# A change to a kernel

A Trainium2 kernel in Tile for eight cores. Each change is traced through the code before it is run; then its result is given, and at the end why.

## The inputs

From the reference program:

~~~python
D_MODEL = 1024
BATCH = 1
SEQ = 512
DEPTH = 1
LRU_WIDTH = D_MODEL
LRU_BLOCKS = 8
LRU_BLOCK_W = LRU_WIDTH // LRU_BLOCKS
LRU_CONV = 4
LRU_C = 8.0
HG_EXPAND = 128
HG_HEADS = D_MODEL // HG_EXPAND
HG_KDIM = HG_HEADS * HG_EXPAND
HG_VHEAD = D_MODEL // HG_HEADS
HG_VDIM = HG_HEADS * HG_VHEAD
HG_CHUNK = 32
D_FF = 2816
FFN_CONV = 3
EPS = 1e-6
IN_SPLITS = (LRU_WIDTH, LRU_WIDTH, HG_KDIM, HG_KDIM, HG_VDIM, HG_VDIM, D_MODEL, D_MODEL)
D_IN = LRU_WIDTH * 2 + HG_KDIM * 2 + HG_VDIM * 2 + D_MODEL * 2
kernel_name = "hybrid_rglru_hgrn2_convffn"
_drawn_inputs = setup_float32
def setup_float32(seed: int = 0) -> dict:
    key = jax.random.key(0)
    ks = jax.random.split(key, 24)
    f32 = jnp.float32
    def nrm(k, shape, fan_in):
        return jax.random.normal(k, shape, f32) * (fan_in ** -0.5)
    def gain(k, shape):
        return 1.0 + 0.02 * jax.random.normal(k, shape, f32)
    def bias(k, shape):
        return 0.02 * jax.random.normal(k, shape, f32)
    u = jax.random.uniform(ks[9], (DEPTH, LRU_WIDTH), f32, 0.9, 0.999)
    s = u ** (1.0 / LRU_C)
    lru_lambda = jnp.log(s) - jnp.log1p(-s)
    return {
        "x": jax.random.normal(ks[0], (BATCH, SEQ, D_MODEL), f32),
        "norm_pre_mix": gain(ks[1], (DEPTH, D_MODEL)),
        "w_in": nrm(ks[2], (DEPTH, D_MODEL, D_IN), D_MODEL),
        "conv_a_w": nrm(ks[3], (DEPTH, LRU_CONV, LRU_WIDTH), LRU_CONV),
        "conv_a_b": bias(ks[4], (DEPTH, LRU_WIDTH)),
        "lru_wa": nrm(ks[5], (DEPTH, LRU_BLOCKS, LRU_BLOCK_W, LRU_BLOCK_W), LRU_BLOCK_W),
        "lru_ba": bias(ks[6], (DEPTH, LRU_WIDTH)),
        "lru_wx": nrm(ks[7], (DEPTH, LRU_BLOCKS, LRU_BLOCK_W, LRU_BLOCK_W), LRU_BLOCK_W),
        "lru_bx": bias(ks[8], (DEPTH, LRU_WIDTH)),
        "lru_lambda": lru_lambda,
        "hg_lb_logits": 0.1 * jax.random.normal(ks[10], (DEPTH + 1, HG_KDIM), f32),
        "hg_norm_g": gain(ks[11], (DEPTH, HG_VDIM)),
        "w_branch_a": nrm(ks[12], (DEPTH, LRU_WIDTH, D_MODEL), LRU_WIDTH),
        "w_branch_b": nrm(ks[13], (DEPTH, HG_VDIM, D_MODEL), HG_VDIM),
        "w_out": nrm(ks[14], (DEPTH, D_MODEL, D_MODEL), D_MODEL),
        "norm_post_mix": gain(ks[15], (DEPTH, D_MODEL)),
        "norm_pre_ffn": gain(ks[16], (DEPTH, D_MODEL)),
        "w_up": nrm(ks[17], (DEPTH, D_MODEL, 2 * D_FF), D_MODEL),
        "conv_f_w": nrm(ks[18], (DEPTH, FFN_CONV, 2 * D_FF), FFN_CONV),
        "conv_f_b": bias(ks[19], (DEPTH, 2 * D_FF)),
        "w_down": nrm(ks[20], (DEPTH, D_FF, D_MODEL), D_FF),
        "norm_post_ffn": gain(ks[21], (DEPTH, D_MODEL)),
    }
def setup_float32(seed=0):
    import zlib
    import numpy as np
    out = dict(_drawn_inputs(seed))
    spreads = {}
    factors = {'lru_ba': 64.0,
     'lru_bx': 44.114,
     'hg_norm_g': 4.029,
     'norm_post_mix': 3.454,
     'norm_pre_ffn': 3.422,
     'conv_f_b': 3.471,
     'norm_post_ffn': 16.291}
    for name, (base, spread) in spreads.items():
        noise = np.random.default_rng([zlib.crc32(name.encode()), seed]).standard_normal(out[name].shape)
        drawn = base * np.exp(spread * noise) if base else spread * noise
        out[name] = __import__('jax').numpy.asarray(drawn.astype(out[name].dtype))
    for name, factor in factors.items():
        out[name] = (out[name] * factor).astype(out[name].dtype)
    return out
def setup_inputs():
    return {k: jnp.asarray(v).astype(jnp.bfloat16) for k, v in setup_float32(0).items()}
~~~

## The kernel

This version passes the check below.

~~~python
import math
from concourse import mybir
import concourse.bass as bass
BF = mybir.dt.bfloat16
F32 = mybir.dt.float32
A = mybir.ActivationFunctionType
ALU = mybir.AluOpType
ET = mybir.EngineType
EPS = 1e-6
G8 = [list(range(8))]
FF = 2816
FC = FF // 8
AXES = ("core_a", "core_b", "hbm")
def input_shard_spec():
    return {
        "conv_a_w": (None, None, AXES),
        "conv_a_b": (None, AXES),
        "lru_wa": (None, AXES, None, None),
        "lru_ba": (None, AXES),
        "lru_wx": (None, AXES, None, None),
        "lru_bx": (None, AXES),
        "lru_lambda": (None, AXES),
        "hg_lb_logits": (None, AXES),
        "hg_norm_g": (None, AXES),
        "w_branch_a": (None, None, AXES),
    }
def kernel(tc, ins, outs):
    nc = tc.nc
    out = outs[0]
    with tc.sbuf_pool(name="sb", bufs=1) as sb, tc.psum_pool(name="psA", bufs=3) as pA, tc.psum_pool(
        name="psB", bufs=5
    ) as pB, tc.sbuf_pool(name="rg", bufs=15) as rg, tc.sbuf_pool(name="rb", bufs=12) as rb_:
        pid = nc.sync.partition_id()
        with tc.manual_schedule(engines={ET.PE, ET.Activation, ET.DVE, ET.Pool, ET.SP}):
            _body(nc, tc, ins, out, sb, rg, rb_, pA, pB, pid)
def _body(nc, tc, ins, out, sb, rg, rb_, pA, pB, pid):
    act, dve, pool, pe, sp = nc.scalar, nc.vector, nc.gpsimd, nc.tensor, nc.sync
    def S(name, shape, dt=F32, tag=None):
        if tag is None and dt == F32 and math.prod(shape[1:]) == 512:
            return rg.tile(shape, dt, name=name, tag="ring")
        if tag is None and dt == BF and math.prod(shape[1:]) == 512 and name not in ("ones", "att_sb", "kT0", "kT1"):
            return rb_.tile(shape, dt, name=name, tag="ringb")
        if tag is None:
            return sb.tile(shape, dt, name=name)
        return sb.tile(shape, dt, name=name, tag=tag)
    def PA(name, shape, dt=F32):
        return pA.tile(shape, dt, name=name, tag="A")
    def PB(name, shape, dt=F32):
        return pB.tile(shape, dt, name=name, tag="B")
    x = ins["x"][0]
    xt = S("xt", [128, 4, 1024], BF, tag="xt")
    pr = S("pr", [11, 128], BF)
    dve.memset(pr[:], 0.0)
    prgx = S("prgx", [8, 128], BF)
    act.dma_start(out=prgx[:], in_=ins["norm_pre_mix"][0].rearrange("(k p) -> k p", p=128))
    act.dma_start(out=pr[0:4, :], in_=ins["conv_a_w"][0])
    act.dma_start(out=pr[4:5, :], in_=ins["conv_a_b"][:, :])
    act.dma_start(out=pr[5:6, :], in_=ins["lru_ba"][:, :])
    act.preload_act_table_set("natural_log_exp_and_others")
    xv = x.rearrange("(i p) c -> p i c", p=128)
    for h in range(2):
        sp.dma_start(out=xt[:, :, h * 512 : h * 512 + 512], in_=xv[:, :, h * 512 : h * 512 + 512])
    w_in = ins["w_in"][0]
    wga = S("wga", [128, 8, 8, 128], BF, tag="wgt")
    wg = {g: wga[:, g] for g in range(8)}
    chain = []
    def dep(d, on, why):
        tc.add_manual_dep(
            d.ins, on.ins.name,
            mybir.DependencyInfo(mybir.DependencyClass.Sync, mybir.DependencyReason.DATA), reason=why,
        )
    def paced(dma, depth, gate=None):
        chain.append(dma)
        if depth and len(chain) > depth:
            dep(dma, chain[-1 - depth], "pace")
        if gate is not None:
            dep(dma, gate, "gate")
        return dma
    def load_w(g, h0=0, h1=8):
        paced(sp.dma_start(
            out=wg[g][:, h0:h1],
            in_=w_in[h0 * 128 : h1 * 128, bass.ds(pid * 128 + g * 1024, 128)].rearrange("(k p) c -> p k c", p=128),
        ), 0)
    load_w(0, 0, 4)
    load_w(0, 4, 8)
    load_w(3)
    lwa = S("lwa", [128, 128], BF)
    lwx = S("lwx", [128, 128], BF)
    load_w(2)
    sp.dma_start(out=lwa[:], in_=ins["lru_wa"][0, 0])
    sp.dma_start(out=lwx[:], in_=ins["lru_wx"][0, 0])
    for g in (4, 1, 5, 6, 7):
        load_w(g)
    w_a = S("w_a", [128, 8, 128], BF)
    sp.dma_start(out=w_a[:], in_=ins["w_branch_a"][0].rearrange("(k p) c -> p k c", p=128))
    xm = S("xm", [64, 1024], BF)
    sp.dma_start(out=xm[:], in_=x[bass.ds(pid * 64, 64), :])
    prc = S("prc", [8, FC], BF)
    cfw = ins["conv_f_w"][0].rearrange("t (v c) -> t v c", v=2)
    for t in range(3):
        sp.dma_start(out=prc[t * 2 : t * 2 + 2], in_=cfw[t, :, bass.ds(pid * FC, FC)])
    cfb = ins["conv_f_b"][0].rearrange("(v c) -> v c", v=2)
    sp.dma_start(out=prc[6:8], in_=cfb[:, bass.ds(pid * FC, FC)])
    w_b = S("w_b", [128, 8, 1024], BF, tag="wb")
    w_o = S("w_o", [128, 8, 1024], BF)
    for h in range(8):
        paced(sp.dma_start(out=w_b[:, h], in_=ins["w_branch_b"][0, h * 128 : h * 128 + 128]), 5)
    w_ov = ins["w_out"][0].rearrange("(k p) c -> p k c", p=128)
    def load_wo(h0, h1, gate=None):
        for h in range(h0, h1):
            k, c = slice(h % 4 * 2, h % 4 * 2 + 2), slice(h // 4 * 512, h // 4 * 512 + 512)
            paced(sp.dma_start(out=w_o[:, k, c], in_=w_ov[:, k, c]), 5, gate)
            gate = None
    load_wo(0, 2)
    w_up = S("w_up", [128, 8, 2, FC], BF, tag="wgt")
    def load_up(v, gate=None):
        for h in range(2):
            paced(sp.dma_start(
                out=w_up[:, h * 4 : h * 4 + 4, v],
                in_=ins["w_up"][0, h * 512 : h * 512 + 512, bass.ds(pid * FC + v * FF, FC)].rearrange(
                    "(k p) c -> p k c", p=128
                ),
            ), 4, gate)
            gate = None
    w_d = [S(f"w_d{j}", [128, 8, 1024], BF, tag="wb" if j == 0 else None) for j in range(3)]
    wdv = ins["w_down"][0].rearrange("(r q) c -> q r c", q=FC)
    FT = [(0, 128), (128, 128), (256, 96)]
    def load_wd(js, gate=None, h0=0, h1=4):
        for j in js:
            o, n = FT[j]
            for h in range(h0, h1):
                paced(
                    sp.dma_start(out=w_d[j][0:n, h * 2 : h * 2 + 2], in_=wdv[o : o + n, h * 2 : h * 2 + 2, :]), 3, gate
                )
                gate = None
    ident = S("ident", [128, 128], BF)
    pool.memset(ident[:], 1.0)
    pool.affine_select(
        out=ident[:], in_=ident[:], pattern=[[1, 128]], compare_op=ALU.is_equal, fill=0.0, base=0, channel_multiplier=-1
    )
    for dst, n in (
        (pr[6:7, :], ins["lru_bx"][:, :]), (pr[7:8, :], ins["lru_lambda"][:, :]), (pr[8:10, :], ins["hg_lb_logits"][:, :]),
        (pr[10:11, :], ins["hg_norm_g"][:, :]),
    ):
        pool.dma_start(out=dst, in_=n)
    pr2 = S("pr2", [24, 128], BF)
    for i, n in enumerate(("norm_post_mix", "norm_pre_ffn", "norm_post_ffn")):
        pool.dma_start(out=pr2[i * 8 : i * 8 + 8, :], in_=ins[n][0].rearrange("(k p) -> k p", p=128))
    idf = S("idf", [128, 128])
    ones = S("ones", [128, 512], BF)
    dve.memset(ones[:], 1.0)
    cst = S("cst", [128, 4])
    dve.memset(cst[:, 0:1], EPS)
    dve.memset(cst[:, 1:2], 1e-18)
    dve.memset(cst[:, 2:3], math.log(0.5))
    eps_b, tiny_b, lnh_b = cst[:, 0:1], cst[:, 1:2], cst[:, 2:3]
    dve.tensor_copy(idf[:], ident[:])
    att_sb = S("att_sb", [128, 512], BF)
    mask = S("mask", [128, 128], BF)
    pool.memset(mask[:], 1.0)
    pool.affine_select(
        out=mask[:], in_=mask[:], pattern=[[1, 128]], compare_op=ALU.is_ge, fill=0.0, base=0, channel_multiplier=-1
    )
    pool.memset(mask[0:64, 64:128], 0.0)
    pool.memset(att_sb[:], 0.0)
    kT = S("kT0", [128, 4, 128], BF)
    vz = [S(f"vz{e}", [128, 4, 128], BF, tag=f"vz{e}") for e in range(2)]
    for e in range(2):
        pool.memset(vz[e][(1 - e) * 64 : (2 - e) * 64], 0.0)
    xaz = S("xaz", [128, 515], BF)
    pool.memset(xaz[:, 0:3], 0.0)
    yaR = [S(f"yaR{h}", [128, 8, 256], BF) for h in range(2)]
    zaR = S("zaR", [128, 8, 64], BF, tag="zaR")
    sbR = S("sbR", [128, 8, 64], BF, tag="sbR")
    ybR = S("ybR", [128, 8, 64], BF, tag="ybR")
    h2R = [S(f"h2R{h}", [128, 8, 256], BF) for h in range(2)]
    yRs = [S(f"yR{j}", [128, 8, 64], BF, tag=f"yR{j}") for j in range(3)]
    finR = S("finR", [64, 8, 1024], BF)
    warm = PA("warm", [128, 512])
    for i in range(6):
        pe.matmul(warm[:], lhsT=ones[:, 0:128], rhs=ones[:], start=True, stop=True)
    outs_ = [yaR[0][:], yaR[1][:], zaR[:], sbR[:], ybR[:], h2R[0][:], h2R[1][:], yRs[0][:], yRs[1][:], yRs[2][0:96], finR[:]]
    col = tc.collective(replica_groups=G8, shared_outs=outs_, sems=11)
    cc = col.__enter__()
    cs = cc.sems
    a2a_pat = dict(rearrange="R p S t -> S p R t")
    ag_pat = dict(repeat="R p f -> S p R f")
    def send_a2a(dst, src, sem):
        cc.remote_dma_broadcast_einops(dst, src, remote_sem=cs[sem], **a2a_pat)
        cc.wait_inc(cs[sem], 16, acquire=[dst])
    def send_ag(dst, src, sem):
        cc.remote_dma_broadcast_einops(dst, src, remote_sem=cs[sem], **ag_pat)
        cc.wait_inc(cs[sem], 16, acquire=[dst])
    ss = S("ss", [128, 2, 4])
    sr = S("sr", [128, 4])
    junk = S("junk", [128, 512], BF)
    junk2 = S("junk2", [128, 512], BF)
    rst = S("rst", [128, 4])
    xT = S("xT", [128, 8, 512], BF, tag="xT")
    xTp = [PB(f"xTp{c}", [128, 2, 512], BF) for c in range(4)]
    prm = S("prm", [128, 11])
    gx = S("prg", [128, 8])
    prgp = PA("prgp", [128, 8], BF)
    prp = PA("prp", [128, 11], BF)
    pe.transpose(prgp[:], prgx[:], ident[0:8, 0:8])
    dve.tensor_copy(gx[:], prgp[:])
    def square(h, i, eng):
        sl = xt[:, i, h * 512 : h * 512 + 512]
        if eng is act:
            act.activation(junk[:], sl, A.Square, accum_out=ss[:, h, i : i + 1])
        else:
            dve.scalar_tensor_tensor(
                out=junk2[:], in0=sl, scalar=1.0, in1=sl, op0=ALU.mult, op1=ALU.mult, accum_out=ss[:, h, i : i + 1]
            )
    sp_ = S("sp_", [128, 12])
    for h in range(2):
        for k in range(h * 4, h * 4 + 4):
            for i in range(4):
                pe.transpose(
                    xTp[k // 2][:, k % 2, i * 128 : (i + 1) * 128], xt[:, i, k * 128 : (k + 1) * 128], ident[:]
                )
        if h == 1:
            pe.transpose(prp[:], pr[:], ident[0:11, 0:11])
        for k in range(h * 4, h * 4 + 4):
            if k == 6:
                dve.tensor_copy(prm[:], prp[:])
            dve.tensor_scalar(
                out=xT[:, k], in0=xTp[k // 2][:, k % 2], scalar1=gx[:, k : k + 1], scalar2=None, op0=ALU.mult
            )
        for i in range(4):
            square(h, i, act if (h, i) != (1, 3) else dve)
    dve.tensor_tensor(out=sr[:], in0=ss[:, 0], in1=ss[:, 1], op=ALU.add)
    act.activation(sr[:], sr[:], A.Ln, scale=1.0 / 1024, bias=eps_b)
    act.activation(rst[:], sr[:], A.Exp, scale=-0.5)
    xas = S("xas", [128, 512])
    def proj(name, w, mids=(), src=None):
        p = PA(name, [128, 512])
        mids = dict(mids)
        for k in range(8):
            pe.matmul(p[:], lhsT=w[:, k], rhs=(xT if src is None else src)[:, k], start=k == 0, stop=k == 7)
            if k in mids:
                mids[k]()
        return p
    xa = proj("xa", wg[0])
    act.activation(xas[:], xa[:], A.Copy)
    act.activation(sp_[:, 0:1], prm[:, 7:8], A.Abs)
    act.activation(sp_[:, 1:2], sp_[:, 0:1], A.Exp, scale=-1.0)
    act.activation(sp_[:, 2:3], sp_[:, 1:2], A.Ln, bias=1.0)
    act.preload_act_table_set("exp_and_others")
    cd = S("cd", [128, 4, 128], BF, tag="cd")
    for j in range(4):
        pool.tensor_scalar(out=cd[:, j], in0=ident[:], scalar1=prm[:, j : j + 1], scalar2=1.0, op0=ALU.mult, op1=ALU.mult)
    dve.tensor_scalar(out=sp_[:, 3:4], in0=prm[:, 7:8], scalar1=-1.0, scalar2=0.0, op0=ALU.mult, op1=ALU.max)
    dve.tensor_tensor(out=sp_[:, 6:7], in0=prm[:, 8:9], in1=prm[:, 9:10], op=ALU.subtract)
    dve.tensor_scalar(out=sp_[:, 10:12], in0=prm[:, 5:7], scalar1=0.5, scalar2=None, op0=ALU.mult)
    hgn = S("hgn", [128, 1])
    dve.tensor_scalar(out=hgn[:], in0=prm[:, 10:11], scalar1=0.5, scalar2=None, op0=ALU.mult)
    dve.tensor_tensor(out=sp_[:, 3:4], in0=sp_[:, 3:4], in1=sp_[:, 2:3], op=ALU.add)
    dve.tensor_scalar(out=sp_[:, 4:5], in0=sp_[:, 3:4], scalar1=-4.0, scalar2=None, op0=ALU.mult)
    dve.tensor_scalar(out=sp_[:, 5:6], in0=sp_[:, 3:4], scalar1=4.0, scalar2=None, op0=ALU.mult)
    sc2, nsc2 = sp_[:, 4:5], sp_[:, 5:6]
    act.activation(sp_[:, 6:7], sp_[:, 6:7], A.Tanh, scale=0.5)
    rbp = PB("rbp", [128, 4, 128])
    def rbp_mm():
        for i in range(4):
            pe.matmul(
                rbp[:, i], lhsT=rst[:, i : i + 1].to_broadcast([128, 128]), rhs=idf[:], start=True, stop=True,
                skip_group_check=True,
            )
    fz = proj("fz", wg[3], {4: rbp_mm})
    rbx = S("rbx", [128, 512], tag="rbx")
    rbpf = rbp[:].rearrange("p a b -> p (a b)")
    dve.tensor_tensor(out=xaz[:, 3:515], in0=xas[:], in1=rbpf, op=ALU.mult)
    dve.tensor_copy(rbx[:], rbpf)
    fzz = S("fzz", [128, 512])
    dve.tensor_tensor(out=fzz[:], in0=fz[:], in1=rbx[:], op=ALU.mult)
    rbb = S("rbb", [128, 512], BF, tag="rbb")
    act.activation(rbb[:], rbx[:], A.Copy)
    thf = S("thf", [128, 512])
    dve.tensor_scalar(out=sp_[:, 7:8], in0=sp_[:, 6:7], scalar1=-0.25, scalar2=0.25, op0=ALU.mult, op1=ALU.add)
    dve.tensor_scalar(out=sp_[:, 8:9], in0=sp_[:, 7:8], scalar1=-1.0, scalar2=None, op0=ALU.mult)
    dve.tensor_scalar(out=sp_[:, 9:10], in0=sp_[:, 7:8], scalar1=-1.0, scalar2=1.0, op0=ALU.mult, op1=ALU.add)
    Bc, nBc, Ac = sp_[:, 7:8], sp_[:, 8:9], sp_[:, 9:10]
    xcp = PB("xcp", [128, 512])
    for j in range(4):
        pe.matmul(xcp[:], lhsT=cd[:, j], rhs=xaz[:, j : j + 512], start=j == 0, stop=j == 3)
    rp = PB("rp", [128, 512])
    ip = PB("ip", [128, 512])
    xcb = S("xcb", [128, 512], BF)
    xTn = S("xTn", [128, 8, 512], BF, tag="xt")
    def xn(eng, k):
        eng.tensor_tensor(out=xTn[:, k], in0=xT[:, k], in1=rbb[:], op=ALU.mult)
    xn(dve, 0)
    act.activation(xcb[:], xcp[:], A.Identity, bias=prm[:, 4:5])
    act.activation(thf[:], fzz[:], A.Tanh, scale=0.5)
    def ri_mm():
        pe.matmul(rp[:], lhsT=lwa[:], rhs=xcb[:], start=True, stop=True)
        pe.matmul(ip[:], lhsT=lwx[:], rhs=xcb[:], start=True, stop=True)
    q = proj("q", wg[2], {4: ri_mm})
    thr = S("thr", [128, 512])
    act.activation(thr[:], rp[:], A.Tanh, scale=0.5, bias=sp_[:, 10:11])
    a = S("a", [128, 512])
    act.activation(a[:], thr[:], A.Exp, scale=sc2, bias=sc2)
    thi = S("thi", [128, 512])
    act.activation(thi[:], ip[:], A.Tanh, scale=0.5, bias=sp_[:, 11:12])
    T = S("T", [128, 512])
    act.activation(T[:], thr[:], A.Tanh, scale=nsc2, bias=nsc2)
    act.preload_act_table_set("natural_log_exp_and_others")
    f = S("f", [128, 512])
    dve.tensor_scalar(out=f[:], in0=thf[:], scalar1=Bc, scalar2=Ac, op0=ALU.mult, op1=ALU.add)
    for k in range(1, 5):
        xn(dve, k)
    kk = S("kk", [128, 512])
    a2 = S("a2", [128, 512])
    xn(pool, 5)
    pool.tensor_scalar(out=kk[:], in0=thf[:], scalar1=nBc, scalar2=Bc, op0=ALU.mult, op1=ALU.add)
    xn(pool, 6)
    pool.tensor_tensor(out=a2[:], in0=a[:], in1=a[:], op=ALU.mult)
    xn(pool, 7)
    qz = S("qz", [128, 512])
    dve.tensor_tensor(out=qz[:], in0=q[:], in1=rbx[:], op=ALU.mult)
    uu = S("uu", [128, 512])
    dve.scalar_tensor_tensor(out=uu[:], in0=thi[:], scalar=1.0, in1=xcb[:], op0=ALU.add, op1=ALU.mult)
    dve.scalar_tensor_tensor(out=a2[:], in0=a2[:], scalar=1.0, in1=T[:], op0=ALU.add, op1=ALU.mult)
    lf = S("lf", [128, 512])
    th = [slice(0, 256), slice(256, 512)]
    for c in th:
        act.activation(lf[:, c], f[:, c], A.Ln)
    act.activation(a2[:], a2[:], A.Ln, bias=tiny_b)
    act.activation(a2[:], a2[:], A.Exp, scale=0.5, bias=lnh_b)
    pool.tensor_tensor(out=uu[:], in0=uu[:], in1=a2[:], op=ALU.mult)
    v = PA("v", [128, 4, 128])
    for i in range(4):
        for k in range(8):
            pe.matmul(
                v[:, i], lhsT=xT[:, k, i * 128 : (i + 1) * 128], rhs=wg[4][:, k],
                start=(i == 0 and k == 0), stop=(i == 3 and k == 7), skip_group_check=True,
            )
    vt = S("vt", [128, 4, 128], BF)
    dve.tensor_tensor(out=vt[:], in0=v[:], in1=rst[:].unsqueeze(2).to_broadcast([128, 4, 128]), op=ALU.mult)
    for e in range(2):
        pool.tensor_copy(vz[e][e * 64 : e * 64 + 64], vt[e * 64 : e * 64 + 64])
    Gc = S("Gc", [128, 8, 64])
    Gf = Gc[:].rearrange("p a b -> p (a b)")
    for c in th:
        dve.tensor_tensor_scan(
            out=Gf[:, c], data0=ones[:, c], data1=lf[:, c], initial=0.0 if c.start == 0 else Gf[:, 255:256],
            op0=ALU.mult, op1=ALU.add,
        )
    gd = S("gd", [128, 8, 64])
    for h in range(2):
        n = slice(h * 4, h * 4 + 4)
        dve.tensor_tensor(
            out=gd[:, n], in0=Gc[:, n], in1=Gc[:, n, 31:32].to_broadcast([128, 4, 64]), op=ALU.subtract
        )
    Ad = S("Ad", [128, 7])
    An = S("An", [128, 8])
    dve.memset(An[:, 7:8], 0.0)
    dve.tensor_tensor(out=Ad[:], in0=Gc[:, 1:8, 31], in1=Gc[:, 0:7, 31], op=ALU.subtract)
    Fi = S("Fi", [128, 512])
    Fq = S("Fq", [128, 512])
    gdf = gd[:].rearrange("p a b -> p (a b)")
    for c in th:
        act.activation(Fi[:, c], gdf[:, c], A.Exp, scale=-1.0)
    act.activation(Fq[:], gdf, A.Exp)
    act.activation(An[:, 0:7], Ad[:], A.Exp)
    act.preload_act_table_set("gelu_apprx_tanh_and_others")
    AnE = S("AnE", [128, 64, 8], tag="AnE")
    pool.tensor_copy(AnE[:], An[:].unsqueeze(1).to_broadcast([128, 64, 8]))
    ga = proj("ga", wg[1], src=xTn)
    og = proj("og", wg[5], src=xTn)
    ktb = S("ktb", [128, 512], BF)
    for c in th:
        dve.tensor_tensor(out=ktb[:, c], in0=kk[:, c], in1=Fi[:, c], op=ALU.mult)
    qtb = S("qtb", [128, 512], BF)
    dve.tensor_tensor(out=qtb[:], in0=qz[:], in1=Fq[:], op=ALU.mult)
    kTp = PB("kTp", [128, 4, 128], BF)
    att = PB("att", [128, 4, 128])
    dS = [PB(f"dS{h}", [128, 64, 8]) for h in range(2)]
    def kT_mm():
        for i in range(4):
            pe.transpose(kTp[:, i], ktb[:, i * 128 : (i + 1) * 128], ident[:])
        dve.tensor_copy(kT[:], kTp[:])
    def att_mm():
        for i in range(4):
            c = slice(i * 128, (i + 1) * 128)
            pe.matmul(att[:, i], lhsT=ktb[:, c], rhs=qtb[:, c], start=True, stop=True, skip_group_check=True)
    def dS_mm():
        for h in range(2):
            for n in range(8):
                i, e = n // 2, n % 2
                pe.matmul(
                    dS[h][:, :, n], lhsT=kT[:, i], rhs=vz[e][:, i, h * 64 : h * 64 + 64], start=True, stop=True,
                    skip_group_check=True,
                )
    gA = proj("gA", wg[6], {0: kT_mm, 2: att_mm, 4: dS_mm}, src=xTn)
    attv = att_sb[:].rearrange("p (a b) -> p a b", a=4)
    act.activation(attv, att[:], A.Copy)
    pool.affine_select(
        out=attv, in_=attv, pattern=[[0, 4], [1, 128]], compare_op=ALU.is_ge, fill=0.0, base=0, channel_multiplier=-1
    )
    pool.memset(attv[0:64, :, 64:128], 0.0)
    gel = S("gel", [128, 512], BF)
    act.activation(gel[:], ga[:], A.Gelu_apprx_tanh)
    tho = S("tho", [128, 512])
    act.activation(tho[:], og[:], A.Tanh, scale=0.5)
    thA = S("thA", [128, 512])
    act.activation(thA[:], gA[:], A.Tanh, scale=0.5)
    act.preload_act_table_set("natural_log_exp_and_others")
    hh = S("hh", [128, 512], BF)
    dve.tensor_tensor_scan(out=hh[:], data0=a[:], data1=uu[:], initial=0.0, op0=ALU.mult, op1=ALU.add)
    U = S("U", [128, 128, 8], BF)
    ya = [S(f"ya{h}", [128, 256], BF) for h in range(2)]
    for h in range(2):
        dve.tensor_tensor_scan(
            out=U[:, h * 64 : h * 64 + 64].rearrange("p e n -> p (e n)"),
            data0=dS[h][:].rearrange("p e n -> p (e n)"),
            data1=AnE[:].rearrange("p e n -> p (e n)"),
            initial=0.0, op0=ALU.add, op1=ALU.mult,
        )
        if h == 0:
            for j in range(2):
                c = slice(j * 256, j * 256 + 256)
                gate = dve.tensor_tensor(out=ya[j][:], in0=hh[:, c], in1=gel[:, c], op=ALU.mult)
                send_ag(yaR[j][:], ya[j][:], 0 if j == 0 else 10)
    load_wo(2, 5, gate)
    dve.scalar_tensor_tensor(out=tho[:], in0=tho[:], scalar=1.0, in1=og[:], op0=ALU.add, op1=ALU.mult)
    oT = PB("oT", [128, 512])
    sq = S("sq", [128, 512], BF)
    yn = S("yn", [128, 512])
    ssb = PB("ssb", [128, 512])
    def oT_mm():
        for i in range(4):
            pe.matmul(
                oT[:, i * 128 : (i + 1) * 128], lhsT=vt[:, i], rhs=att_sb[:, i * 128 : (i + 1) * 128],
                start=i == 0, stop=False, skip_group_check=True,
            )
        for n in range(1, 8):
            pe.matmul(
                oT[:, n * 64 : (n + 1) * 64], lhsT=U[:, :, n - 1], rhs=qtb[:, n * 64 : (n + 1) * 64],
                start=False, stop=n == 7, skip_group_check=True,
            )
        for c in th:
            act.activation(sq[:, c], oT[:, c], A.Square)
        dve.scalar_tensor_tensor(out=yn[:], in0=oT[:], scalar=hgn[:], in1=tho[:], op0=ALU.mult, op1=ALU.mult)
    def ssb_mm():
        for c in th:
            pe.matmul(
                ssb[:, c], lhsT=ones[:, 0:128], rhs=sq[:, c], start=c.start == 0, stop=c.start > 0, skip_group_check=True
            )
    gB = proj("gB", wg[7], {3: oT_mm, 6: ssb_mm}, src=xTn)
    rb = S("rb", [128, 512])
    xmp = PB("xmp", [128, 8, 64], BF)
    for k in range(8):
        pe.transpose(xmp[:, k], xm[:, k * 128 : (k + 1) * 128], ident[0:64, 0:64])
    pr2p = PB("pr2p", [128, 24], BF)
    pe.transpose(pr2p[:], pr2[:], ident[0:24, 0:24])
    prcp = PB("prcp", [128, 3, 8], BF)
    for j, (o, n) in enumerate(FT):
        pe.transpose(prcp[0:n, j], prc[:, o : o + n], ident[0:8, 0:8])
    pmc = S("pmc", [128, 3, 8])
    dve.tensor_copy(pmc[:, 0:2], prcp[:, 0:2])
    dve.tensor_copy(pmc[0:96, 2], prcp[0:96, 2])
    pm2 = S("pm2", [128, 24])
    dve.tensor_copy(pm2[:], pr2p[:])
    for c in th:
        act.activation(rb[:, c], ssb[:, c], A.Ln, scale=1.0 / 128, bias=eps_b)
    yb = S("yb", [128, 512], BF)
    for c in th:
        act.activation(rb[:, c], rb[:, c], A.Exp, scale=-0.5)
        dve.tensor_tensor(out=yb[:, c], in0=yn[:, c], in1=rb[:, c], op=ALU.mult)
    act.preload_act_table_set("exp_and_others")
    thB = S("thB", [128, 512], BF)
    act.activation(thB[:], gB[:], A.Tanh, scale=0.5)
    act.preload_act_table_set("natural_log_exp_and_others")
    send_a2a(ybR[:], yb[:].rearrange("p (s t) -> p s t", s=8), 3)
    send_a2a(sbR[:], thB[:].rearrange("p (s t) -> p s t", s=8), 1)
    zap = PA("zap", [128, 512])
    def zap_mm(h):
        for k in range(8):
            pe.matmul(
                zap[:, h * 256 : h * 256 + 256], lhsT=w_a[:, k], rhs=yaR[h][:, k], start=(h == 0 and k == 0),
                stop=(h == 1 and k == 7), skip_group_check=True,
            )
    def filler(n, name):
        p = PA(name, [128, 512])
        for i in range(n):
            pe.matmul(p[:], lhsT=ones[:, 0:128], rhs=ones[:], start=True, stop=True)
    zap_mm(0)
    zap_mm(1)
    xmT = S("xmT", [128, 8, 64], tag="xmT")
    act.activation(xmT[:], xmp[:], A.Copy)
    g1b = pm2[:, 0:8].unsqueeze(2).to_broadcast([128, 8, 64])
    g2b = pm2[:, 8:16].unsqueeze(2).to_broadcast([128, 8, 64])
    xmb = S("xmb", [128, 8, 64], BF)
    act.activation(xmb[:], xmp[:], A.Copy)
    zaG = S("zaG", [128, 512], BF)
    gate = dve.scalar_tensor_tensor(out=zaG[:], in0=thA[:], scalar=1.0, in1=zap[:], op0=ALU.add, op1=ALU.mult)
    send_a2a(zaR[:], zaG[:].rearrange("p (s t) -> p s t", s=8), 2)
    load_wo(5, 8, gate)
    load_up(0)
    load_up(1)
    load_wd([1], h1=1)
    def mm64(name, w, rhs):
        ps = [PB(name + "ab"[c], [128, 4, 64]) for c in range(2)]
        for c in range(2):
            for k in range(8):
                for m in range(4):
                    mm = c * 4 + m
                    pe.matmul(
                        ps[c][:, m], lhsT=w[:, k, mm * 128 : (mm + 1) * 128], rhs=rhs[:, k],
                        start=(k == 0 and m == 0), stop=(k == 7 and m == 3), skip_group_check=True,
                    )
        return ps
    zb = mm64("zb", w_b, ybR)
    mx2 = S("mx2", [128, 8, 64])
    mxb = S("mxb", [128, 8, 64], BF)
    hs = [slice(0, 4), slice(4, 8)]
    for c in hs:
        dve.scalar_tensor_tensor(
            out=mx2[:, c], in0=sbR[:, c], scalar=1.0, in1=zb[c.start // 4][:], op0=ALU.add, op1=ALU.mult
        )
        dve.tensor_tensor(out=mxb[:, c], in0=mx2[:, c], in1=zaR[:, c], op=ALU.add)
    o2 = mm64("o2", w_o, mxb)
    osq = S("osq", [128, 8, 64], BF)
    og1 = S("og1", [128, 8, 64], BF)
    for c in hs:
        act.activation(osq[:, c], o2[c.start // 4][:], A.Square)
        dve.tensor_tensor(out=og1[:, c], in0=o2[c.start // 4][:], in1=g1b[:, c], op=ALU.mult)
    def colsum(name, src):
        p = PB(name, [128, 64])
        for m in range(8):
            pe.matmul(p[:], lhsT=ones[:, 0:128], rhs=src[:, m], start=m == 0, stop=m == 7)
        return p
    p0 = colsum("p0", osq)
    r1 = S("r1", [128, 64])
    r1b = S("r1b", [128, 64], BF)
    act.activation(r1[:], p0[:], A.Ln, scale=0.25 / 1024, bias=eps_b)
    act.activation(r1b[:], r1[:], A.Exp, scale=-0.5, bias=lnh_b)
    act.activation(r1[:], r1[:], A.Exp, scale=-0.5, bias=lnh_b)
    xb = S("xb", [128, 8, 64], BF)
    xsq = S("xsq", [128, 8, 64], BF)
    for c in hs:
        dve.tensor_tensor(out=xb[:, c], in0=og1[:, c], in1=r1b[:].unsqueeze(1).to_broadcast([128, 4, 64]), op=ALU.mult)
    for c in hs:
        dve.tensor_tensor(out=xb[:, c], in0=xb[:, c], in1=xmb[:, c], op=ALU.add)
        if c.start == 0:
            act.activation(xsq[:, c], xb[:, c], A.Square)
        else:
            dve.tensor_tensor(out=xsq[:, c], in0=xb[:, c], in1=xb[:, c], op=ALU.mult)
    filler(4, "fill0")
    p1 = colsum("p1", xsq)
    filler(10, "fill1")
    r2 = S("r2", [128, 64])
    r2b = S("r2b", [128, 64], BF)
    act.activation(r2[:], p1[:], A.Ln, scale=1.0 / 1024, bias=eps_b)
    act.activation(r2b[:], r2[:], A.Exp, scale=-0.5)
    xg = S("xg", [128, 8, 64], BF)
    for c in hs:
        dve.tensor_tensor(out=xg[:, c], in0=xb[:, c], in1=g2b[:, c], op=ALU.mult)
    act.preload_act_table_set("gelu_apprx_tanh_and_others")
    for h in range(2):
        h2 = S(f"h2{h}", [128, 4, 64], BF)
        gate = dve.tensor_tensor(
            out=h2[:], in0=xg[:, h * 4 : h * 4 + 4], in1=r2b[:].unsqueeze(1).to_broadcast([128, 4, 64]), op=ALU.mult
        )
        send_ag(h2R[h][:], h2[:].rearrange("p k t -> p (k t)"), 4 + h)
    load_wd([0], gate)
    load_wd([1], h0=1)
    load_wd([2])
    x1 = S("x1", [128, 8, 64], tag="x1")
    pool.tensor_tensor(out=x1[:], in0=og1[:], in1=r1[:].unsqueeze(1).to_broadcast([128, 8, 64]), op=ALU.mult)
    pool.tensor_tensor(out=x1[:], in0=x1[:], in1=xmT[:], op=ALU.add)
    hv = [h2R[h][:].rearrange("p r (k t) -> p r k t", k=4) for h in range(2)]
    cv = {}
    def up_mm(p, v_, j, h):
        o, n = FT[j]
        for k in range(4):
            pe.matmul(
                p[0:n], lhsT=w_up[:, h * 4 + k, v_, o : o + n], rhs=hv[h][:, :, k, :],
                start=h == 0 and k == 0, stop=h == 1 and k == 3,
            )
    def conv3(p, v_, j):
        n = FT[j][1]
        c = S(f"c{j}{v_}", [128, 512])
        act.activation(c[0:n], p[0:n], A.Identity, scale=pmc[0:n, j, 4 + v_ : 5 + v_], bias=pmc[0:n, j, 6 + v_ : 7 + v_])
        for t in (1, 0):
            s = 2 - t
            dve.scalar_tensor_tensor(
                out=c[0:n, s:], in0=p[0:n, : 512 - s], scalar=pmc[0:n, j, t * 2 + v_ : t * 2 + v_ + 1], in1=c[0:n, s:],
                op0=ALU.mult, op1=ALU.add,
            )
        cv[v_, j] = c
    def gelu(j):
        c, n = cv[0, j], FT[j][1]
        act.activation(c[0:n], c[0:n], A.Gelu_apprx_tanh)
    for j, (o, n) in enumerate(FT):
        ps = [(PA if (j, v_) in ((0, 0), (0, 1), (1, 0)) else PB)(f"up{j}{v_}", [128, 512]) for v_ in range(2)]
        for v_, h in [(v_, h) for h in range(2) for v_ in range(2)] if j == 0 else [(v_, h) for v_ in range(2) for h in range(2)]:
            up_mm(ps[v_], v_, j, h)
        conv3(ps[0], 0, j)
        conv3(ps[1], 1, j)
        gelu(j)
        y = S(f"y{j}", [128, 8, 64], BF)
        yf = y[:].rearrange("p a b -> p (a b)")
        dve.tensor_tensor(out=yf[0:n], in0=cv[0, j][0:n], in1=cv[1, j][0:n], op=ALU.mult)
        send_a2a(yRs[j][0:n], y[0:n], 6 + j)
    act.preload_act_table_set("natural_log_exp_and_others")
    o3 = PB("o3", [128, 8, 64])
    for j, (o, n) in enumerate(FT):
        for r in range(8):
            for m in range(8):
                pe.matmul(
                    o3[:, m], lhsT=w_d[j][0:n, r, m * 128 : (m + 1) * 128], rhs=yRs[j][0:n, r],
                    start=(j == 0 and r == 0 and m == 0), stop=(j == 2 and r == 7 and m == 7), skip_group_check=True,
                )
    def rms64(name, src):
        sq_ = S(name + "sq", [128, 8, 64], BF)
        act.activation(sq_[:], src[:], A.Square)
        p = PB(name + "p", [128, 64])
        for m in range(8):
            pe.matmul(p[:], lhsT=ones[:, 0:128], rhs=sq_[:, m], start=m == 0, stop=m == 7)
        r = S(name + "r", [128, 64])
        act.activation(r[:], p[:], A.Ln, scale=1.0 / 1024, bias=eps_b)
        act.activation(r[:], r[:], A.Exp, scale=-0.5)
        return r
    r3 = rms64("r3", o3)
    og3 = S("og3", [128, 8, 64])
    dve.tensor_tensor(
        out=og3[:], in0=o3[:], in1=pm2[:, 16:24].unsqueeze(2).to_broadcast([128, 8, 64]), op=ALU.mult
    )
    dve.tensor_tensor(out=og3[:], in0=og3[:], in1=r3[:].unsqueeze(1).to_broadcast([128, 8, 64]), op=ALU.mult)
    x2 = S("x2", [128, 8, 64], BF)
    dve.tensor_tensor(out=x2[:], in0=og3[:], in1=x1[:], op=ALU.add)
    fp = PB("fp", [64, 1024], BF)
    for k in range(8):
        pe.transpose(fp[:, k * 128 : (k + 1) * 128], x2[:, k], ident[:])
    fin = S("fin", [64, 1024], BF)
    dve.tensor_copy(fin[:], fp[:])
    cc.remote_dma_broadcast_einops(finR[:], fin[:], remote_sem=cs[9], **ag_pat)
    cc.wait_inc(cs[9], 16, acquire=[finR[:]])
    col.__exit__(None, None, None)
    sp.dma_start(out=out[0].rearrange("(r p) c -> p r c", p=64), in_=finR[:])
~~~

## The check

Each version is built for the chip and then run in the instruction-level simulator with its race detector on. The run must end, and the outputs must be finite and agree with the reference within bounds. A version can fail by a data race, a semaphore race, a deadlock, NaN or inf, wrong values, a read of memory that it has not written, or a refusal by the build. The simulator fills memory that was never written with NaN and refuses most reads of bytes that still belong to an earlier tile. Tile gives a tile its slot at its first write; tiles of one tag take their slots in the order in which the code first writes them, while other ready work may be reordered; a deadlock over slots is found when the kernel is built. The race detector takes semaphore waits and drains, with what follows from them, as order. Queue order serves between TensorE's matmuls and transposes, except in the row-tile case below; on another engine it does not order a compute instruction's write after an earlier compute instruction's read, whatever the distance. It also counts as data races, when nothing orders them, two engines on one PSUM bank and 32-partition quadrant, reads included; two matmuls from different row tiles of one tiling mode into one bank and quadrant; and two Pool instructions in which different Q7 cores both read or both write the same 16 partitions, the cores being counted from each operand's start partition. A wait on an engine's compute instruction covers its earlier compute instructions. Most reads of SBUF or PSUM bytes last written under another tensor's name are refused, padding included.

## Change 1, to the kernel above

~~~diff
--- before.py
+++ after.py
@@ -1,6 +1,7 @@
 import math
 from concourse import mybir
 import concourse.bass as bass
+from concourse.libnrt import PhysicalAddress, get_dma_mask_from_physical, logical_to_physical_core_id
 BF = mybir.dt.bfloat16
 F32 = mybir.dt.float32
 A = mybir.ActivationFunctionType
@@ -175,12 +176,12 @@
     ybR = S("ybR", [128, 8, 64], BF, tag="ybR")
     h2R = [S(f"h2R{h}", [128, 8, 256], BF) for h in range(2)]
     yRs = [S(f"yR{j}", [128, 8, 64], BF, tag=f"yR{j}") for j in range(3)]
-    finR = S("finR", [64, 8, 1024], BF)
+    finR = [S(f"finR{h}", [64, 8, 512], BF) for h in range(2)]
     warm = PA("warm", [128, 512])
     for i in range(6):
         pe.matmul(warm[:], lhsT=ones[:, 0:128], rhs=ones[:], start=True, stop=True)
-    outs_ = [yaR[0][:], yaR[1][:], zaR[:], sbR[:], ybR[:], h2R[0][:], h2R[1][:], yRs[0][:], yRs[1][:], yRs[2][0:96], finR[:]]
-    col = tc.collective(replica_groups=G8, shared_outs=outs_, sems=11)
+    outs_ = [yaR[0][:], yaR[1][:], zaR[:], sbR[:], ybR[:], h2R[0][:], h2R[1][:], yRs[0][:], yRs[1][:], yRs[2][0:96], finR[0][:], finR[1][:]]
+    col = tc.collective(replica_groups=G8, shared_outs=outs_, sems=12)
     cc = col.__enter__()
     cs = cc.sems
     a2a_pat = dict(rearrange="R p S t -> S p R t")
@@ -488,8 +489,6 @@
             pe.matmul(p[:], lhsT=ones[:, 0:128], rhs=ones[:], start=True, stop=True)
     zap_mm(0)
     zap_mm(1)
-    xmT = S("xmT", [128, 8, 64], tag="xmT")
-    act.activation(xmT[:], xmp[:], A.Copy)
     g1b = pm2[:, 0:8].unsqueeze(2).to_broadcast([128, 8, 64])
     g2b = pm2[:, 8:16].unsqueeze(2).to_broadcast([128, 8, 64])
     xmb = S("xmb", [128, 8, 64], BF)
@@ -537,7 +536,6 @@
     r1b = S("r1b", [128, 64], BF)
     act.activation(r1[:], p0[:], A.Ln, scale=0.25 / 1024, bias=eps_b)
     act.activation(r1b[:], r1[:], A.Exp, scale=-0.5, bias=lnh_b)
-    act.activation(r1[:], r1[:], A.Exp, scale=-0.5, bias=lnh_b)
     xb = S("xb", [128, 8, 64], BF)
     xsq = S("xsq", [128, 8, 64], BF)
     for c in hs:
@@ -550,11 +548,24 @@
             dve.tensor_tensor(out=xsq[:, c], in0=xb[:, c], in1=xb[:, c], op=ALU.mult)
     filler(4, "fill0")
     p1 = colsum("p1", xsq)
-    filler(10, "fill1")
+    def tok_stats(name, src):
+        p = PB(name, [64, 1])
+        for m in range(8):
+            pe.matmul(p[:], lhsT=src[:, m], rhs=ones[:, 0:1], start=m == 0, stop=m == 7)
+        return p
+    p0t = tok_stats("p0t", osq)
+    ogT = PB("ogT", [64, 1024], BF)
+    for k in range(8):
+        pe.transpose(ogT[:, k * 128 : (k + 1) * 128], og1[:, k], ident[:])
+    filler(8, "fill1")
+    r1t = S("r1t", [64, 1])
+    x1 = S("x1", [64, 1024], tag="x1")
     r2 = S("r2", [128, 64])
     r2b = S("r2b", [128, 64], BF)
     act.activation(r2[:], p1[:], A.Ln, scale=1.0 / 1024, bias=eps_b)
     act.activation(r2b[:], r2[:], A.Exp, scale=-0.5)
+    act.activation(r1t[:], p0t[:], A.Ln, scale=0.25 / 1024, bias=eps_b[0:64])
+    act.activation(r1t[:], r1t[:], A.Exp, scale=-0.5, bias=lnh_b[0:64])
     xg = S("xg", [128, 8, 64], BF)
     for c in hs:
         dve.tensor_tensor(out=xg[:, c], in0=xb[:, c], in1=g2b[:, c], op=ALU.mult)
@@ -568,9 +579,11 @@
     load_wd([0], gate)
     load_wd([1], h0=1)
     load_wd([2])
-    x1 = S("x1", [128, 8, 64], tag="x1")
-    pool.tensor_tensor(out=x1[:], in0=og1[:], in1=r1[:].unsqueeze(1).to_broadcast([128, 8, 64]), op=ALU.mult)
-    pool.tensor_tensor(out=x1[:], in0=x1[:], in1=xmT[:], op=ALU.add)
+    for h in range(2):
+        c = slice(h * 512, h * 512 + 512)
+        dve.scalar_tensor_tensor(
+            out=x1[:, c], in0=ogT[:, c], scalar=r1t[:], in1=xm[:, c], op0=ALU.mult, op1=ALU.add
+        )
     hv = [h2R[h][:].rearrange("p r (k t) -> p r k t", k=4) for h in range(2)]
     cv = {}
     def up_mm(p, v_, j, h):
@@ -606,38 +619,62 @@
         dve.tensor_tensor(out=yf[0:n], in0=cv[0, j][0:n], in1=cv[1, j][0:n], op=ALU.mult)
         send_a2a(yRs[j][0:n], y[0:n], 6 + j)
     act.preload_act_table_set("natural_log_exp_and_others")
-    o3 = PB("o3", [128, 8, 64])
-    for j, (o, n) in enumerate(FT):
-        for r in range(8):
-            for m in range(8):
-                pe.matmul(
-                    o3[:, m], lhsT=w_d[j][0:n, r, m * 128 : (m + 1) * 128], rhs=yRs[j][0:n, r],
-                    start=(j == 0 and r == 0 and m == 0), stop=(j == 2 and r == 7 and m == 7), skip_group_check=True,
-                )
-    def rms64(name, src):
-        sq_ = S(name + "sq", [128, 8, 64], BF)
-        act.activation(sq_[:], src[:], A.Square)
-        p = PB(name + "p", [128, 64])
-        for m in range(8):
-            pe.matmul(p[:], lhsT=ones[:, 0:128], rhs=sq_[:, m], start=m == 0, stop=m == 7)
-        r = S(name + "r", [128, 64])
-        act.activation(r[:], p[:], A.Ln, scale=1.0 / 1024, bias=eps_b)
-        act.activation(r[:], r[:], A.Exp, scale=-0.5)
-        return r
-    r3 = rms64("r3", o3)
-    og3 = S("og3", [128, 8, 64])
-    dve.tensor_tensor(
-        out=og3[:], in0=o3[:], in1=pm2[:, 16:24].unsqueeze(2).to_broadcast([128, 8, 64]), op=ALU.mult
-    )
-    dve.tensor_tensor(out=og3[:], in0=og3[:], in1=r3[:].unsqueeze(1).to_broadcast([128, 8, 64]), op=ALU.mult)
-    x2 = S("x2", [128, 8, 64], BF)
-    dve.tensor_tensor(out=x2[:], in0=og3[:], in1=x1[:], op=ALU.add)
-    fp = PB("fp", [64, 1024], BF)
-    for k in range(8):
-        pe.transpose(fp[:, k * 128 : (k + 1) * 128], x2[:, k], ident[:])
-    fin = S("fin", [64, 1024], BF)
-    dve.tensor_copy(fin[:], fp[:])
-    cc.remote_dma_broadcast_einops(finR[:], fin[:], remote_sem=cs[9], **ag_pat)
-    cc.wait_inc(cs[9], 16, acquire=[finR[:]])
+    o3 = [PB(f"o3{h}", [128, 4, 64]) for h in range(2)]
+    def down(j, r, c):
+        n = FT[j][1]
+        for m in range(4):
+            mm = c * 4 + m
+            pe.matmul(
+                o3[c][:, m], lhsT=w_d[j][0:n, r, mm * 128 : (mm + 1) * 128], rhs=yRs[j][0:n, r],
+                start=(j == 0 and r == 0 and m == 0), stop=(j == 2 and r == 7 and m == 3), skip_group_check=True,
+            )
+    for j in range(3):
+        for r in range(8 if j < 2 else 6):
+            for c in range(2):
+                down(j, r, c)
+    for c in range(2):
+        for r in range(6, 8):
+            down(2, r, c)
+    g3b = pm2[:, 16:24].unsqueeze(2).to_broadcast([128, 8, 64])
+    sq3 = S("sq3", [128, 8, 64], BF)
+    og3 = S("og3", [128, 8, 64], BF)
+    for c in hs:
+        act.activation(sq3[:, c], o3[c.start // 4][:], A.Square)
+        dve.tensor_tensor(out=og3[:, c], in0=o3[c.start // 4][:], in1=g3b[:, c], op=ALU.mult)
+    o3T = [PB(f"o3T{h}", [64, 512], BF) for h in range(2)]
+    def o3_tr(h):
+        for k in range(4):
+            pe.transpose(o3T[h][:, k * 128 : (k + 1) * 128], og3[:, h * 4 + k], ident[:])
+    p3 = tok_stats("p3", sq3)
+    o3_tr(0)
+    o3_tr(1)
+    r3 = S("r3", [64, 1])
+    act.activation(r3[:], p3[:], A.Ln, scale=1.0 / 1024, bias=eps_b[0:64])
+    act.activation(r3[:], r3[:], A.Exp, scale=-0.5)
+    fin = [S(f"fin{h}", [64, 512], BF, tag=f"fin{h}") for h in range(2)]
+    for h in range(2):
+        c = slice(h * 512, h * 512 + 512)
+        dve.scalar_tensor_tensor(
+            out=fin[h][:], in0=o3T[h][:], scalar=r3[:], in1=x1[:, c], op0=ALU.mult, op1=ALU.add
+        )
+    ov = out[0].rearrange("(r p) c -> p r c", p=64)
+    for arm in tc.SwitchCoreId([ET.Pool, ET.SP]):
+        node = arm.node_id_4
+        rank = arm.logical % 8
+        first = arm.logical - rank
+        dst = logical_to_physical_core_id(first, node, trn_type="TRN2")
+        pa = PhysicalAddress.from_phys(dst)
+        mask = get_dma_mask_from_physical(arm.pa.phys, dst)
+        for h in range(2):
+            cc.remote_dma(
+                finR[h][:, rank], fin[h][:], remote_sem=cs[9 + 2 * h], pid=pa.pnc, routing_id=pa.rid, dma_engine_mask=mask
+            )
+        if rank == 0:
+            total = sum(
+                bin(get_dma_mask_from_physical(logical_to_physical_core_id(first + i, node, trn_type="TRN2"), dst)).count("1")
+                for i in range(8)
+            )
+            for h in range(2):
+                cc.wait_inc(cs[9 + 2 * h], total, acquire=[finR[h][:]])
+                sp.dma_start(out=ov[:, :, h * 512 : h * 512 + 512], in_=finR[h][:])
     col.__exit__(None, None, None)
-    sp.dma_start(out=out[0].rearrange("(r p) c -> p r c", p=64), in_=finR[:])
~~~

### Trace

1. The hunks in order.
   - Import of three address helpers.
   - `finR` becomes two tiles `[64, 8, 512]`. `shared_outs` grows to 12 entries and `sems` goes from 11 to 12.
   - `xmT` and its ACT copy are removed, as is the in-place ACT Exp of `r1`.
   - `tok_stats` is added, with `p0t` [64,1] and `ogT` [64,1024] BF on tag B. `fill1` shrinks from 10 to 8. `r1t` and `x1` [64,1024] F32 are new, with two ACT lines on `r1t`.
   - The two Pool lines that made `x1` become two DVE lines.
   - The tail is replaced: `o3` in two banks, `sq3`/`og3` in tag ringb, `p3`, `o3T` x2, `r3`, `fin` x2, then `SwitchCoreId` arms with `remote_dma`, `wait_inc` and the output DMA.

2. Values of the new `x1`. The old one was `og1*r1 + xmT`, channel-major. The new one is `ogT*r1t + xm`, token-major. `pe.transpose(ogT[:, k*128:(k+1)*128], og1[:, k], ident[:])` turns [128 channels, 64 tokens] into [64,128], so column k*128+p holds channel k*128+p. Trips k=0, 3, 7 write columns 0, 384, 896. `xm` holds x rows pid*64 to pid*64+63 with the same channel order. Agreement holds element by element.

3. Does `r1t` equal the former `r1`? `tok_stats` uses `lhsT=src[:, m]` ([128,64]) and `rhs=ones[:, 0:1]`, giving out[t] = the sum over p, accumulated over m=0..7 with start only at m=0. That is the column sum `colsum` broadcasts. The Ln has scale 0.25/1024 and bias EPS; the Exp has scale -0.5 and bias ln 0.5, as before. `eps_b[0:64]` and `lnh_b[0:64]` were written by the memsets on `cst`. The Ln and Exp stand ahead of the gelu table preload on ACT, so the active set holds both functions.

4. Is the removed `r1` Exp missed anywhere? `r1b` still takes its Exp from the Ln result in `r1`. The only reader of the second Exp was the removed Pool line. `xmT` likewise had only the removed Pool line as reader. Nothing dangles.

5. Operand legality of the DVE lines. For `x1`, `in0=ogT` is PSUM and `in1=xm` and `r1t` are SBUF, all from partition 0. The final line has `o3T[h]` in PSUM and `r3`, `x1` in SBUF. Each has one PSUM tensor input, which the Trainium skill's PSUM page permits VectorE. The transposes write bf16 with unit step and even runs into a 2048-byte bank, so every element lands at its own address. Legal.

6. PSUM slots, tag B with 5 buffers. First writes run zba, zbb, o2a, o2b, p0, p1, p0t, ogT. p1 can take zba's bank, since the `mx2` lines that free it stand long before on DVE. p0t can take zbb's, and ogT one of o2's, freed after `osq` and `og1`. Then come up11, up20, up21. Can `ogT` be held while its reader waits on a later PE instruction? Its reader is the DVE `x1` pair, which waits for `r1t` (ACT, from p0t) and stands ahead of every conv. No cycle.

7. Tail slots: o30, o31, p3, o3T0, o3T1 make exactly five. Their predecessors up11, up20, up21 are read by `conv3`, which precedes `y2`; the j=2 matmuls need the arriving `yRs[2]`. p3 waits for both `sq3` halves, which need only o3. No later B tile exists. Closed.

8. Accumulation in `o3`. Loop j=0, r=0: `down(0,0,0)` starts on o3[0] at m=0, `down(0,0,1)` on o3[1] at m=0. Later m overwrite cleared bits. For j=2, r=0..5 interleave c; then c=0 runs r=6,7, and c=1 runs r=6,7, stopping at r=7, m=3. Every (j,r,c,m) occurs once: (8+8+6+2)=24 pairs per half. Each half has its own bank, so neither start clears the other's bits. ACT Square and the DVE product both read one bank; Tile's bank tracker serialises that pair.

9. Ring tags. `og3` as BF with 512 elements goes to ringb, replacing `x2`; the float ring loses one. `fin` is tagged, so it is outside the rings. `og1` is now read last by PE transposes, ahead of the `y` tiles. No longer lifetime blocks a slot. Space: `xmT` frees 2048 bytes, `x1` gains 2048, `finR` keeps 16 KiB, `fin` keeps 2 KiB; only tiny [64,1] tiles are new.

10. Precision: `og3` is rounded to bf16 before multiplication by `r3`. Formerly `x2` was rounded to bf16 after. One extra relative rounding near 2^-9, on the order of the output's own rounding.

11. Final gather. Semaphores: h=0 uses `cs[9]`, h=1 `cs[11]`; `cs[10]` stays with `yaR[1]`, and 12 sems cover index 11. Every rank sends `fin[h]` [64,512] into `finR[h][:, rank]` ([64,512]) on `first`. Rank 0 waits for `total`, the sum over i=0..7 of the popcounts of the same masks the senders pass. Is the count consistent? The earlier wait of 16 for eight senders would match two engines each, 8 x 2 = 16; the sum follows the masks whatever they are. Both sides use the same helper with (sender, dst), so they agree.

12. Does another increment meet these waits? `cs[9]` and `cs[11]` each have one use. The wait needs all increments, so every slice has landed before `sp.dma_start` reads, with `acquire=[finR[h][:]]`. `finR` has no earlier local tile in its slots, and both halves are listed in `shared_outs`.

13. Only rank 0 writes `out`; earlier every core did. Which core's `out` the check compares is not in the printed lines. Rank 0's copy covers r=0..7, p=0..63 and both halves, so all 512x1024 elements. Whether the other cores' unwritten outputs count stays open. `remote_dma`'s internals are also unprinted.

14. Weighing: arithmetic, slots, flags and operands all close. The riskiest new access is rank 0's read of `finR[h]`, closed by `cc.wait_inc(cs[9 + 2 * h], total, acquire=[finR[h][:]])`. The remaining doubt is the single-core output and the arms. A pass is forecast.

Verdict before the run: it passes the check (chance of passing: 71 in 100).

### Result

The version passed the check.

## Why change 1 passed

A near version read memory that it had not written, or went out of bounds:

~~~text
concourse.bass_interp.WorkerFailure: Worker process crashed during simulation: 2 (exit code 1), 3 (exit code 1), 4 (exit code 1), 5 (exit code 1), 6 (exit code 1), 7 (exit code 1), 8 (exit code 1)
Worker 2 raised RuntimeError: Attempt to read data for sbuf tensor finR0_205 (id: 42) accessed memory that's uninitialized
(The other workers' errors are in this exception's `raised`, and on stderr.)
~~~

From that version to this one:

~~~diff
--- before.py
+++ after.py
@@ -658,5 +658,6 @@
             out=fin[h][:], in0=o3T[h][:], scalar=r3[:], in1=x1[:, c], op0=ALU.mult, op1=ALU.add
         )
-    for arm in tc.SwitchCoreId([ET.Pool]):
+    ov = out[0].rearrange("(r p) c -> p r c", p=64)
+    for arm in tc.SwitchCoreId([ET.Pool, ET.SP]):
         node = arm.node_id_4
         rank = arm.logical % 8
@@ -676,6 +677,4 @@
             for h in range(2):
                 cc.wait_inc(cs[9 + 2 * h], total, acquire=[finR[h][:]])
+                sp.dma_start(out=ov[:, :, h * 512 : h * 512 + 512], in_=finR[h][:])
     col.__exit__(None, None, None)
-    ov = out[0].rearrange("(r p) c -> p r c", p=64)
-    for h in range(2):
-        sp.dma_start(out=ov[:, :, h * 512 : h * 512 + 512], in_=finR[h][:])
~~~

The tail could most easily have broken at the read of `finR`. Every core sends its slice only to `first`, through `cc.remote_dma(finR[h][:, rank], fin[h][:], ...)`, so on the other seven cores nothing ever writes `finR[h]`. Both output DMAs, `sp.dma_start(out=ov[:, :, h * 512 : h * 512 + 512], in_=finR[h][:])` for h=0 and h=1, must therefore run on rank 0 alone. They do, because they stand under `if rank == 0:` inside the arm, and `ET.SP` in `tc.SwitchCoreId([ET.Pool, ET.SP])` brings the SP queue into the switch.

On rank 0, `wait_inc` by default only declares the gain. The read of `finR[h]` in that arm waits for `total`, which sums the same masks the eight senders pass.

The near version issued the two output DMAs after `col.__exit__`, outside the arms, on every core. Its message names workers 2 to 8, seven workers, and worker 2's error is a read of `finR0_205` as uninitialized. That fits seven cores without arrivals; worker 1 is likely rank 0.

The deciding rule, from the check's text and the message, is that a DMA's read of never-written SBUF memory is refused. The removed `wait_inc(cs[9], 16, acquire=[finR[:]])` went with a broadcast that filled `finR` on all cores.

On a chip. No chip run of this version is shown, and a pass in the simulator leaves that open.

The trace in hindsight. The forecast was right. Steps 11 to 13 decided it: equal counts, and rank 0 as the only reader. Step 13 says that only rank 0 writes `out` but never says that the other seven `finR` copies stay unwritten, which is the real hazard. Its doubt about the single-core output is settled by the pass.

Step 12's "The wait needs all increments" holds for rank 0's dependent read; the line itself executes nothing.

Step 9's "`og1` is now read last by PE transposes" is true: the `x1` Pool read is gone, and no other reader follows the transposes of `og1`. 

Step 13 left the unprinted `remote_dma` internals open.

To carry over. When a broadcast to all cores becomes a send to one core, check that every read of the receive buffer runs only on that core, with the issuing engine inside the switch, and waits there for the count its senders add.
